# A change to a kernel

A Trainium2 kernel in raw Bass for eight cores. Each change is traced through the code before it is run; then its result is given, and at the end why.

## The inputs

From the reference program:

~~~python
D_MODEL = 1024
BATCH = 4
SEQ = 4096
DEPTH = 1
DEC_BATCH = 32
DEC_SEQ = 8
PAST_LEN = 8192
PAGE_SIZE = 128
N_DA_HEADS = 4
DA_DK = 64
DA_DV = 128
DA_WIDTH = N_DA_HEADS * DA_DV
QK_WIDTH = N_DA_HEADS * 2 * DA_DK
N_SG_GROUPS = 4
SG_CH = (D_MODEL - DA_WIDTH) // N_SG_GROUPS
SG_WIDTH = N_SG_GROUPS * SG_CH
CHUNK = 128
IN_WIDTH = 2 * QK_WIDTH + DA_WIDTH + 2 * SG_WIDTH
MIX_WIDTH = DA_WIDTH + SG_WIDTH
N_BUCKETS = 32
MAX_DISTANCE = 128
Q_BLOCK = 128
N_EXPERT_GROUPS = 4
EXPERTS_PER_GROUP = 4
N_EXPERTS = N_EXPERT_GROUPS * EXPERTS_PER_GROUP
TOP_K_IN_GROUP = 2
D_EXPERT = 512
N_MOD = 6
EPS = 1e-6
def setup_inputs(seed: int = 0) -> dict:
    key = jax.random.key(seed)
    ks = jax.random.split(key, 32)
    n_pages = PAST_LEN // PAGE_SIZE
    n_pool = (DEC_BATCH * n_pages * 5) // 4
    f32 = jnp.float32
    def nrm(k, shape, s):
        return jax.random.normal(k, shape, f32) * s
    page_table = jax.random.permutation(ks[6], n_pool)[:DEC_BATCH * n_pages]
    page_table = page_table.reshape(DEC_BATCH, n_pages).astype(jnp.int32)
    return {
        'x_prompt': nrm(ks[0], (BATCH, SEQ, D_MODEL), 1.0),
        'x_sample': nrm(ks[1], (DEC_BATCH, DEC_SEQ, D_MODEL), 1.0),
        'c_prompt': nrm(ks[2], (BATCH, D_MODEL), 1.0),
        'c_sample': nrm(ks[3], (DEC_BATCH, D_MODEL), 1.0),
        'cache_k': nrm(ks[4], (n_pool, DEPTH, PAGE_SIZE, N_DA_HEADS, 2 * DA_DK), 1.0),
        'cache_v': nrm(ks[5], (n_pool, DEPTH, PAGE_SIZE, N_DA_HEADS, DA_DV), 1.0),
        'page_table': page_table,
        'w_ada': nrm(ks[7], (DEPTH, D_MODEL, N_MOD * D_MODEL), 0.5 * D_MODEL ** -0.5),
        'b_ada': nrm(ks[8], (DEPTH, N_MOD * D_MODEL), 0.01),
        'w_in': nrm(ks[9], (DEPTH, D_MODEL, IN_WIDTH), D_MODEL ** -0.5),
        'w_o': nrm(ks[10], (DEPTH, MIX_WIDTH, D_MODEL), MIX_WIDTH ** -0.5),
        'lam_q1': nrm(ks[11], (DEPTH, DA_DK), 0.1),
        'lam_k1': nrm(ks[12], (DEPTH, DA_DK), 0.1),
        'lam_q2': nrm(ks[13], (DEPTH, DA_DK), 0.1),
        'lam_k2': nrm(ks[14], (DEPTH, DA_DK), 0.1),
        'g_subln': 1.0 + nrm(ks[15], (DEPTH, DA_DV), 0.02),
        'rel_bias': nrm(ks[16], (N_BUCKETS, N_DA_HEADS), 0.5),
        'g_sg_ln': 1.0 + nrm(ks[17], (DEPTH, N_SG_GROUPS, SG_CH), 0.02),
        'b_sg_ln': nrm(ks[18], (DEPTH, N_SG_GROUPS, SG_CH), 0.02),
        'w_s': nrm(ks[19], (DEPTH, N_SG_GROUPS, CHUNK, CHUNK), CHUNK ** -0.5),
        'b_s': 1.0 + nrm(ks[20], (DEPTH, N_SG_GROUPS, CHUNK), 0.1),
        'w_rg': nrm(ks[21], (DEPTH, D_MODEL, N_EXPERT_GROUPS), D_MODEL ** -0.5),
        'b_rg': nrm(ks[22], (DEPTH, N_EXPERT_GROUPS), 0.01),
        'w_re': nrm(ks[23], (DEPTH, D_MODEL, N_EXPERTS), D_MODEL ** -0.5),
        'b_re': nrm(ks[24], (DEPTH, N_EXPERTS), 0.01),
        'w_gate': nrm(ks[25], (DEPTH, N_EXPERTS, D_MODEL, D_EXPERT), D_MODEL ** -0.5),
        'w_up': nrm(ks[26], (DEPTH, N_EXPERTS, D_MODEL, D_EXPERT), D_MODEL ** -0.5),
        'w_down': nrm(ks[27], (DEPTH, N_EXPERTS, D_EXPERT, D_MODEL), D_EXPERT ** -0.5),
        'g_final': 1.0 + nrm(ks[28], (D_MODEL,), 0.02),
    }
~~~

## The kernel

This version passes the check below. Parts that the changes do not touch are left out, as marked.

~~~python
import numpy as np
import concourse.bass as bass
import concourse.mybir as mybir
F32 = mybir.dt.float32
BF16 = mybir.dt.bfloat16
I32 = mybir.dt.int32
AF = mybir.ActivationFunctionType
ALU = mybir.AluOpType
AX = mybir.AxisListType
_ESZ = {}
def _esz(dt):
    s = str(dt)
# ... lines 13 to 22 left out
def box(ap):
# ... lines 24 to 27 left out
    off = ap.offset
# ... lines 29 to 31 left out
    if tn.startswith('PSum'):
        f0 = (off % dims[0][0]) * esz
        end = f0 + (sum((c - 1) * abs(s) for s, c in dims[1:]) + 1) * esz
# ... lines 35 to 59 left out
class Prog:
# ... lines 61 to 113 left out
    def mm(self, out, lhsT, rhs, start=True, stop=True, **kw):
        return self._add('pe', 'c', lambda e: e.matmul(out, lhsT, rhs, start=start, stop=stop, **kw),
                         [lhsT, rhs], [out])
    def tr(self, out, in_, ident):
        return self._add('pe', 'c', lambda e: e.transpose(out, in_, ident), [in_, ident], [out])
    def act(self, out, in_, func, bias=0.0, scale=1.0, accum_out=None):
        rd = [in_]
        if not isinstance(bias, (int, float)):
            rd.append(bias)
        if not isinstance(scale, (int, float)):
            rd.append(scale)
        kw = {}
        if accum_out is not None:
            kw['accum_out'] = accum_out
        return self._add('act', 'c', lambda e: e.activation(out, in_, func, bias=bias, scale=scale, **kw),
                         rd, [out, accum_out])
    def ts(self, eng, out, in0, s1, s2=None, op0=ALU.mult, op1=None, accum_out=None):
        rd = [in0]
        if not isinstance(s1, (int, float)):
            rd.append(s1)
        if s2 is not None and not isinstance(s2, (int, float)):
            rd.append(s2)
        kw = {}
        if op1 is not None:
            kw['op1'] = op1
        if accum_out is not None:
            kw['accum_out'] = accum_out
        return self._add(eng, 'c', lambda e: e.tensor_scalar(out, in0, s1, s2, op0, **kw), rd, [out, accum_out])
    def tt(self, eng, out, in0, in1, op):
        return self._add(eng, 'c', lambda e: e.tensor_tensor(out, in0, in1, op), [in0, in1], [out])
    def stt(self, eng, out, in0, scalar, in1, op0, op1):
        rd = [in0, in1]
        if not isinstance(scalar, (int, float)):
            rd.append(scalar)
        return self._add(eng, 'c', lambda e: e.scalar_tensor_tensor(out, in0, scalar, in1, op0, op1), rd, [out])
    def copy(self, eng, out, in_):
        if eng == 'act':
            return self._add('act', 'c', lambda e: e.copy(out, in_), [in_], [out])
        return self._add(eng, 'c', lambda e: e.tensor_copy(out, in_), [in_], [out])
    def red(self, eng, out, in_, op, axis=AX.X):
        return self._add(eng, 'c', lambda e: e.tensor_reduce(out, in_, axis, op), [in_], [out])
    def recip(self, out, in_):
        return self._add('dve', 'c', lambda e: e.reciprocal(out, in_), [in_], [out])
    def memset(self, eng, ap, val):
        return self._add(eng, 'c', lambda e: e.memset(ap, val), [], [ap])
    def dma(self, q, out, in_, extra_reads=(), **kw):
        kind = 'sw' if q == 'pool' else 'dma'
        return self._add(q, kind, lambda e: e.dma_start(out=out, in_=in_, **kw), [in_] + list(extra_reads), [out])
    def custom(self, eng, kind, fn, reads, writes):
        return self._add(eng, kind, fn, reads, writes)
    def emit(self):
# ... lines 165 to 202 left out
        for op in ops:
# ... lines 204 to 217 left out
            for key, val in need.items():
# ... lines 219 to 221 left out
                op.waits.append((key, val))
                nwaits += 1
        self.stats = dict(n_ops=len(ops), n_waits=nwaits, marked=dict(cnt), n_dma=dict(di))
        import contextlib
        with contextlib.ExitStack() as st:
            esem = {}
            for e in ['pe', 'act', 'dve', 'pool']:
                for k in range((cnt.get(e, 0) + EPOCH - 1) // EPOCH + 1):
                    esem[(e, k)] = st.enter_context(nc.semaphore('es_%s_%d' % (e, k)))
# ... lines 231 to 233 left out
            def run(e, eng):
# ... lines 235 to 243 left out
                if e == 'sp':
                    for s_, o in last_on_sem.items():
                        eng.wait_ge(dsem[s_], o.semval)
# ... lines 247 to 264 left out
D = 1024
EPS = 1e-6
LAM_INIT = 0.2
NCORES = 8
NEG = -30000.0
# ... lines 270 to 273 left out
def _pblk(t, pos):
    return (t // 2) * 4 + (t % 2) + 2 * pos
NT = 48
TPS = 12
def build_program(do_sample=True):
    nc = bass.Bass("TRN2", target_bir_lowering=False)
    def din(name, shape, dt=F32):
        return nc.dram_tensor(name, list(shape), dt, kind="ExternalInput").ap()
# ... lines 282 to 307 left out
    lstr_in = din("lstr", [128, 128], BF16)
    iotab_in = din("iotab", [128, 128], BF16)
    gfin_in = din("gfin", [1, D])
    ident_in = din("ident", [128, 128], BF16)
    identf_in = din("identf", [128, 128])
    sel_in = din("sel", [5, 160])
    if do_sample:
# ... lines 315 to 324 stand in the diff
    kp = dout("kp", [2048, 512])
    vp = dout("vp", [2048, 512])
    ks = dout("ks", [32, 512])
    vso = dout("vso", [32, 512])
    sgv = dout("sgv", [32, 512])
# ... lines 330 to 334 left out
    P = Prog(nc)
    with contextlib.ExitStack() as st:
      if True:
            def sb(name, shape, dt):
                return st.enter_context(nc.sbuf_tensor("s_" + name, list(shape), dt))
            A1 = sb("A1", [128, 52480], BF16)
            A2 = sb("A2", [128, 20480], BF16)
            idb = sb("idb", [128, 128], BF16)
            idf = sb("idf", [128, 128], F32)
            onesb = sb("onesb", [128, 128], BF16)
# ... lines 345 to 355 left out
            sml = sb("sml", [128, 64], F32)
            ssb = sb("ssb", [128, 64], F32)
            xt = [sb("xt%d" % i, [128, D], F32) for i in range(2)]
            sq = sb("sq", [128, D], BF16)
            cst = sb("cst", [128, 8], F32)
            xn = [sb("xn%d" % i, [128, D], BF16) for i in range(4)]
            W3 = sb("W3", [128, 13312], BF16)
            QT = A1[:, 0:8192].rearrange("p (h t) -> p h t", h=4)
            SGT = A1[:, 8192:16384].rearrange("p (g t) -> p g t", g=4)
# ... lines 365 to 371 stand in the diff
            SH2 = [A1[:, 16384 + i * 2048:16384 + (i + 1) * 2048].bitcast(F32) for i in range(4)]
            h2b = [A1[:, 24576 + i * 1024:24576 + (i + 1) * 1024] for i in range(2)]
            WST = [A1[:, i * 12288:(i + 1) * 12288] for i in range(4)]
            WIN = A2[:, 0:20480].rearrange("p (k n) -> p k n", k=8)
            WO = A2[:, 0:8192].rearrange("p (k n) -> p k n", k=8)
            RTALL = A2[:, 16384:16384 + 2048].bitcast(F32)
# ... lines 378 to 381 left out
            vst = W3[:, 5120:6144].bitcast(F32)
            k16 = W3[:, 6144:6656]
            uT = W3[:, 6656:7680].rearrange("p (g t) -> p g t", g=4)
            vln = W3[:, 7680:8704].bitcast(F32)
            vlb = W3[:, 8704:9216]
            sqv = W3[:, 9216:10240].bitcast(F32)
            gtmp = W3[:, 10240:11264].bitcast(F32)
# ... lines 389 to 396 stand in the diff
            x1b = W3[:, 2048:4096].bitcast(F32)
            xnf = W3[:, 4096:6144].bitcast(F32)
            tmpf = W3[:, 6144:8192].bitcast(F32)
            xg = [W3[:, i * 1024:(i + 1) * 1024] for i in range(3)]
            xT = [W3[:, 3072 + i * 1024:3072 + (i + 1) * 1024].rearrange("p (k t) -> p k t", k=8) for i in range(2)]
            hrow = [W3[:, 5120 + i * 512:5120 + (i + 1) * 512] for i in range(2)]
            hTt = [W3[:, 6144 + i * 512:6144 + (i + 1) * 512].rearrange("p (f t) -> p f t", f=4) for i in range(2)]
            silt = [W3[:, 7168 + i * 1024:7168 + (i + 1) * 1024].bitcast(F32) for i in range(2)]
            yst = [W3[:, 9216 + i * 2048:9216 + (i + 1) * 2048].bitcast(F32) for i in range(2)]
            pall = st.enter_context(nc.psum_tensor("pb", [128, 4096], F32))
            pb = [pall[:, i * 512:(i + 1) * 512] for i in range(8)]
            pbi = [0]
            nbanks = [8]
            def nextbank():
                b = pb[pbi[0] % nbanks[0]]
                pbi[0] += 1
                return b
# ... lines 414 to 427 left out
            def pcopy(eng, out, in_):
                if eng == 'act':
                    P.act(out, in_, AF.Copy)
                else:
                    P.copy(eng, out, in_)
# ... lines 433 to 453 left out
            neglam = sml[:, 5:6]
            P.ts('dve', sml[:, 9:10], sml[:, 8:9], 1.0 - LAM_INIT, None, op0=ALU.mult)
            gsubc = sml[:, 9:10]
# ... lines 457 to 466 left out
            scs = xt[1][0:5, :]
            P.act(scs, cint, AF.Silu)
            b0 = nextbank()
            for kc in range(8):
                P.tr(b0[:, kc * 5:(kc + 1) * 5], scs[:, kc * 128:(kc + 1) * 128], idf[0:5, 0:5])
            scT = sq[:, 0:40].rearrange("p (k r) -> p k r", k=8)
# ... lines 473 to 478 stand in the diff
                P.dma('pool', wa, w_ada[:, n * 256:(n + 1) * 256].rearrange("(k p) n -> p k n", p=128))
                P.dma('sp', bac[0:5, 0:256], b_ada[:, n * 256:(n + 1) * 256].to_broadcast([5, 256]))
                bk = nextbank()
                for kc in range(8):
                    P.mm(bk[0:5, 0:256], scT[:, kc, :], wa[:, kc, :], start=(kc == 0), stop=(kc == 7))
# ... lines 484 to 512 left out
            for i in range(5):
                for h in range(4):
                    col = (i * 4 + h) * 128
# ... lines 516 to 527 left out
            def ln_groups(ps, rows, out_f32, out_bf):
# ... lines 529 to 532 left out
                pv = ps.rearrange("p (g c) -> p g c", g=4)
# ... lines 534 to 547 left out
                P.copy('dve', out_bf, out_f32)
            nbanks[0] = 7
            bNorm = pb[7]
            def prepass(e):
# ... lines 552 to 557 stand in the diff
                for i in range(n // 128):
                    for h in range(4):
                        c = col + i * 4 + h
                        P.mm(bNorm[:, c:c + 1], v[:, h, i * 128:(i + 1) * 128], onesb[:, 0:1])
            for g in range(8):
# ... lines 563 to 577 left out
                for j in range(4):
                    pblk = g * 4 + j
# ... lines 580 to 601 left out
                for hh in range(2):
                    bk = nextbank()
                    for h2 in range(2):
                        h = hh * 2 + h2
                        for dk in range(8):
                            P.mm(bk[:, h2 * 256:(h2 + 1) * 256], WIN[:, dk, h * 128:(h + 1) * 128], hT[:, dk, 0:256],
                                 start=(dk == 0), stop=(dk == 7))
# ... lines 609 to 615 stand in the diff
                        gi = hh * 2 + h2
                        for dk in range(8):
                            P.mm(bk[:, h2 * 256:(h2 + 1) * 256], WIN[:, dk, 1536 + gi * 128:1536 + (gi + 1) * 128], hT[:, dk, 0:256],
                                 start=(dk == 0), stop=(dk == 7))
                    pcopy(evac_eng(), uT[:, hh * 2:hh * 2 + 2, :], bk[:].rearrange("p (h t) -> p h t", h=2))
# ... lines 621 to 644 left out
            SK = sb("SK", [128, 4, 32], BF16)
            SVs = [xn[1 + s_ // 2][0:8, (s_ % 2) * 512:(s_ % 2 + 1) * 512] for s_ in range(4)]
            SQ = sb("SQ", [128, 4, 32], BF16)
# ... lines 648 to 681 left out
            for dk in range(8):
                P.mm(bk[0:32, :], hT[:, dk, 0:32], WIN[:, dk, 2048:2560], start=(dk == 0), stop=(dk == 7))
            ln_groups(bk[0:32, :], 32, vln[0:32, :], vlb[0:32, :])
            P.dma('sp', sgv, vln[0:32, :])
            bk2 = nextbank()
            for gi in range(4):
# ... lines 688 to 695 stand in the diff
            bk = nextbank()
# ... lines 697 to 774 stand in the diff
                for half in range(2):
                    bk = nextbank()
                    for fc in range(8):
                        P.mm(bk[0:rows, :], mT_chunks[fc], WO[:, fc, half * 512:(half + 1) * 512], start=(fc == 0), stop=(fc == 7))
# ... lines 779 to 805 left out
            lstr = A1[:, 32768:32896]
            iotab = A1[:, 32896:33024]
            P.dma('sp', rc, rconst_in)
            P.dma('sp', lstr, lstr_in)
            P.dma('sp', iotab, iotab_in)
            for t in range(16):
# ... lines 812 to 965 stand in the diff
            gfinA = xn[0][:].bitcast(F32)
            gfinB = xn[1][:].bitcast(F32)
            P.dma('sp', gfinA, gfin_in[:, 0:512].to_broadcast([128, 512]))
            P.dma('sp', gfinB, gfin_in[:, 512:1024].to_broadcast([128, 512]))
            RB = A2[:, 0:8192]
            HL = A1[:, 26624:26624 + 34 * 2 * NT].rearrange("p (i k t) -> p i k t", k=2, t=NT)
            routed = router(P, LG, RW, RB, HL, rc, lstr, iotab, onesb, nextbank)
            w1, w2, slots, tok, widx = routed
            def gather(dst, table, col, skip):
                kw = dict(bounds_check=2047, oob_is_err=False) if skip else {}
                P.custom('pool', 'sw',
                         lambda e: e.indirect_dma_start(out=dst, out_offset=None, in_=table,
                                                        in_offset=bass.IndirectOffsetOnAxis(ap=col, axis=0), **kw),
                         [col, table], [dst])
# ... lines 980 to 985 left out
            def x_turn(i):
                bv = banks['X'][0][:].bitcast(BF16)
# ... lines 988 to 999 left out
            def h_turn(i):
                bv = banks['H'][0][:].bitcast(BF16)
# ... lines 1002 to 1039 left out
            FB = [[A1[:, (j * 5 + k) * 2048:(j * 5 + k + 1) * 2048].bitcast(F32) for k in range(5)] for j in range(3)]
# ... lines 1041 to 1046 left out
            def finalize(blk):
                rows = 128 if blk < 16 else 32
                Gt = G2p if blk < 16 else G2s
                y1, y2, xb, t_, o_ = [a_[0:rows, :] for a_ in FB[blk % 3]]
# ... lines 1051 to 1072 left out
def router(P, LG, RW, RB, hl, rc, lstr, iotab, onesb, nextbank):
    B = 17
    at = [0]
# ... lines 1076 to 1129 left out
    P.mm(Rv, lstr, M, start=True, stop=False)
# ... lines 1131 to 1140 left out
    tiles = buf(16)
# ... lines 1142 to 1148 left out
    pos = buf(B * 16).rearrange("p (b e) -> p b e", e=16)
# ... lines 1150 to 1162 left out
    same = buf(NT)
# ... lines 1164 to 1194 left out
def _t5_bucket_np(n):
    n = np.maximum(n, 0)
    nf = np.maximum(n, 1).astype(np.float32)
    large = 16 + (np.log(nf / 16) / np.log(128 / 16) * 16).astype(np.int32)
    large = np.minimum(large, 31)
    return np.where(n < 16, n, large)
_CACHE = {}
DO_SAMPLE = True
def kernel(x_prompt, x_sample, c_prompt, c_sample, cache_k, cache_v, page_table,
# ... lines 1204 to 1206 left out
    A = lambda a: np.ascontiguousarray(np.asarray(a))
    x_prompt = A(x_prompt); x_sample = A(x_sample)
    rel_bias = A(rel_bias)
# ... lines 1210 to 1212 left out
    nc, P = _CACHE[key]
# ... lines 1214 to 1261 left out
    shared = dict(
        w_ada=A(w_ada)[0], b_ada=A(b_ada), w_in=A(w_in)[0], w_o=A(w_o)[0], lam4=lam4,
        gsub=np.ascontiguousarray(A(g_subln).reshape(128, 1)),
        b31=np.ascontiguousarray(rel_bias[31:32, :]),
        gsg=A(g_sg_ln).reshape(1, 512), bsg=A(b_sg_ln).reshape(1, 512),
        wsT=wsT, tril=tril, wsS=wsS, trilS=trilS, bs=bs0.reshape(1, 512), bsS=bsS,
        wr=wr, br=br, w_exp=w_exp, rconst=rconst, lstr=lstr, iotab=iotab,
        gfin=A(g_final).reshape(1, D), ident=ident, identf=identf, sel=sel,
    )
# ... lines 1271 to 1291 stand in the diff
        b, cpar = c // 2, c % 2
        order = []
        for g in range(8):
            order += [_own_block(cpar, 2 * g), _own_block(cpar, 2 * g + 1),
                      _partner_block(cpar, 2 * g), _partner_block(cpar, 2 * g + 1)]
        xb = x_prompt[b].reshape(32, 128, D)
# ... lines 1298 to 1312 left out
        m.update(xp=xpc, xs=np.ascontiguousarray(x_sample[4 * c:4 * c + 4].reshape(32, D)), cin=cinc, biasg=bg, maskg=mg)
# ... lines 1314 to 1340 left out
~~~

## The check

Each version is built for the chip and then run in the instruction-level simulator with its race detector on. The run must end, and the outputs must be finite and agree with the reference within bounds. A version can fail by a data race, a semaphore race, a deadlock, NaN or inf, wrong values, a read of memory that it has not written, or a refusal by the build. The simulator fills memory that was never written with NaN and refuses most reads of bytes that still belong to an earlier tile. The race detector takes semaphore waits and drains, with what follows from them, as order. Queue order serves between TensorE's matmuls and transposes, except in the row-tile case below; on another engine it does not order a compute instruction's write after an earlier compute instruction's read, whatever the distance. It also counts as data races, when nothing orders them, two engines on one PSUM bank and 32-partition quadrant, reads included; two matmuls from different row tiles of one tiling mode into one bank and quadrant; and two Pool instructions in which different Q7 cores both read or both write the same 16 partitions, the cores being counted from each operand's start partition. A wait on an engine's compute instruction covers its earlier compute instructions. Most reads of SBUF or PSUM bytes last written under another tensor's name are refused, padding included.

## Change 1, to the kernel above

~~~diff
--- before.py
+++ after.py
@@ -315,10 +315,11 @@
         cache_k = din("cache_k", [2560 * 128, 512])
         cache_v = din("cache_v", [2560 * 128, 512])
         pt_in = din("pt", [128, 64], I32)
-        sbias_in = din("sbias", [128, 136])
-        smask_in = din("smask", [128, 136])
-        sb31_in = din("sb31", [128, 1])
-        dsel_in = din("dsel", [128, 64])
+        sbias_in = din("sbias", [128, 256])
+        snew_in = din("snew", [8, 128])
+        sb31_in = din("sb31", [1, 64])
+        dsel_in = din("dsel", [64, 64])
+        blk_in = din("blkm", [32, 512], BF16)
         pidx_in = din("pidx", [128, 1])
     yp = dout("yp", [2048, D])
     ys = dout("ys", [32, D])
@@ -365,7 +366,6 @@
             KT = A1[:, 16384:32768].rearrange("p (h t) -> p h t", h=4)
             VS = A1[:, 32768:49408].rearrange("p (b h c) -> p b h c", b=32, h=4)
             TAIL = A1[:, 49408:52480].bitcast(F32)
-            AO = A2[:, 8192:16384].rearrange("p (t h c) -> p t h c", t=16, h=4)
             gsgB = TAIL[:, 0:512]
             bsgB = TAIL[:, 512:1024]
             bsB = TAIL[:, 1024:1536]
@@ -389,8 +389,13 @@
             wach = [W3[:, 4096 + i * 2048: 4096 + (i + 1) * 2048].rearrange("p (k n) -> p k n", k=8) for i in range(2)]
             mrow = W3[:, 0:512].bitcast(F32)
             bac = W3[:, 512:1024].bitcast(F32)
-            PT = [W3[:, i * 1024:(i + 1) * 1024].rearrange("p (m q) -> p m q", m=2) for i in range(6)]
-            ep = [W3[:, 6144 + i * 512:6144 + (i + 1) * 512].bitcast(F32) for i in range(8)]
+            PT = [W3[:, i * 1024:(i + 1) * 1024].rearrange("p (m q) -> p m q", m=4) for i in range(4)]
+            gt_b = [W3[:, 4096 + i * 2048:4096 + (i + 1) * 2048].rearrange("p (r d) -> p r d", r=4) for i in range(2)]
+            epo = [W3[:, 8192 + i * 256:8192 + (i + 1) * 256].bitcast(F32) for i in range(8)]
+            epe = [W3[:, 10240 + i * 16:10240 + (i + 1) * 16].bitcast(F32) for i in range(8)]
+            epa = [W3[:, 10368 + i * 516:10368 + (i + 1) * 516].bitcast(F32) for i in range(2)]
+            ept = W3[:, 11400:11656].bitcast(F32)
+            epq = W3[:, 11656:11912].bitcast(F32)
             aoT = [W3[:, 8192 + i * 512:8192 + (i + 1) * 512].rearrange("p (h t) -> p h t", h=4) for i in range(2)]
             nsq = W3[:, 11264:13312]
             h2Tf = W3[:, 0:2048].bitcast(F32).rearrange("p (k t) -> p k t", k=8)
@@ -473,6 +478,7 @@
             P.copy('dve', scT, b0[:, 0:40].rearrange("p (k r) -> p k r", k=8))
             selt = sml[0:5, 16:16 + 0]
             selsb = sb("selsb", [5, 160], F32)
+            SMB = sb("SMB", [32, 512], BF16)
             P.dma('sp', selsb[:], sel_in)
             for n in range(24):
                 wa = wach[n % 2]
@@ -552,6 +558,7 @@
                 P.dma('pool', wbscr[e * 128:(e + 1) * 128, :].rearrange("p (a b) -> p a b", a=6),
                       w_exp[e * 128:(e + 1) * 128, :].rearrange("p (a b) -> p a b", a=6),
                       extra_reads=[KT[:, 3, (e % 8) * 512:(e % 8 + 1) * 512]])
+            ppi = [0]
             def norms(src, t0, n, col):
                 v = nsq[:, 0:4 * n].rearrange("p (h t) -> p h t", h=4)
                 P.tt('dve', v, src[:, :, t0:t0 + n], src[:, :, t0:t0 + n], ALU.mult)
@@ -609,7 +616,11 @@
                     pcopy(evac_eng(), QT[:, hh * 2:hh * 2 + 2, t0:t0 + 256], bk[:].rearrange("p (h t) -> p h t", h=2))
                 norms(KT, g * 512, 512, g * 16)
                 norms(QT, t0, 256, 128 + g * 8)
-                prepass(g)
+                prepass(ppi[0])
+                ppi[0] += 1
+                if g % 2:
+                    prepass(ppi[0])
+                    ppi[0] += 1
                 for hh in range(2):
                     bk = nextbank()
                     for h2 in range(2):
@@ -688,8 +699,6 @@
                 P.mm(bk2[:, gi * 32:(gi + 1) * 32], vlb[0:32, gi * 128:(gi + 1) * 128], wtsS[0:32, gi, :])
             P.tt('dve', gtmp[:, 0:128], bk2[:, 0:128], bsSB[:], ALU.add)
             P.tt('dve', SGS[:], gtmp[:, 0:128].rearrange("p (g t) -> p g t", g=4), uT[:, :, 0:32], ALU.mult)
-            for e in range(8, 16):
-                prepass(e)
             mx = sscols(4)
             P.red('dve', mx[:, 0:1], bNorm[:, 0:128], ALU.max)
             P.red('dve', mx[:, 1:2], bNorm[:, 128:192], ALU.max)
@@ -697,78 +706,246 @@
             P.tr(bk[0:2, 0:128], mx[:, 0:2], idf[:])
             P.red('dve', cst[0:2, 1:2], bk[0:2, 0:128], ALU.max)
             P.ts('dve', cst[0:2, 2:3], cst[0:2, 1:2], -1.02 / 16.0, None, op0=ALU.mult)
-            P.memset('dve', cst[0:2, 3:4], 1.0)
+            P.memset('dve', cst[:, 3:4], 1.0)
             bk = nextbank()
             P.mm(bk[:, 0:1], cst[0:2, 3:4].to_broadcast([2, 128]), cst[0:2, 2:3])
             negC = cst[:, 4:5]
             P.copy('dve', negC, bk[:, 0:1])
             units = []
-            for c in range(4):
+            for c in range(8):
                 for h in range(4):
-                    for u in range(4 * c + 4):
+                    for u in range(2 * c + 2):
+                        sp_list = []
                         for pos in range(2):
-                            sp_list = []
-                            if u >= 4 * c:
-                                sp_list.append(((u - 4 * c) * 128, 1 + u % 2 if pos else 0))
-                            if pos == 0 and 4 * c <= u + 1 < 4 * c + 4:
-                                sp_list.append(((u + 1 - 4 * c) * 128, 3 + (u + 1) % 2))
-                            units.append((c, h, u, pos, sp_list))
+                            if u >= 2 * c:
+                                sp_list.append((pos, (u - 2 * c) * 128, 1 + u % 2 if pos else 0))
+                            if pos == 0 and 2 * c <= u + 1 < 2 * c + 2:
+                                sp_list.append((pos, (u + 1 - 2 * c) * 128, 3 + (u + 1) % 2))
+                        units.append((c, h, u, sp_list))
             def s_stage(j):
-                c, h, u, pos, sp_list = units[j]
-                pblk, col0 = _pblk(u, pos), max(u - 4 * c, 0) * 128
-                ps_ = pall[:, (j % 2) * 1024:(j % 2 + 1) * 1024].rearrange("p (m q) -> p m q", m=2)
-                pt_ = PT[j % 6]
-                for m in range(2):
-                    P.mm(ps_[:, m, col0:512], KT[m * 64:(m + 1) * 64, h, pblk * 128:(pblk + 1) * 128],
-                         QT[m * 64:(m + 1) * 64, h, c * 512 + col0:(c + 1) * 512])
-                P.act(pt_[:, :, col0:512], ps_[:, :, col0:512], AF.Exp, bias=negC, scale=0.125)
-                for (a, idx) in sp_list:
-                    P.tt('dve', pt_[:, :, a:a + 128], pt_[:, :, a:a + 128],
+                c, h, u, sp_list = units[j]
+                col0 = max(u - 2 * c, 0) * 128
+                ps_ = pall[:, (j % 2) * 1024:(j % 2 + 1) * 1024].rearrange("p (m q) -> p m q", m=4)
+                pt_ = PT[j % 4]
+                for pos in range(2):
+                    pblk = _pblk(u, pos)
+                    for m in range(2):
+                        P.mm(ps_[:, m * 2 + pos, col0:256], KT[m * 64:(m + 1) * 64, h, pblk * 128:(pblk + 1) * 128],
+                             QT[m * 64:(m + 1) * 64, h, c * 256 + col0:(c + 1) * 256])
+                P.act(pt_[:, :, col0:256], ps_[:, :, col0:256], AF.Exp, bias=negC, scale=0.125)
+                for (pos, a, idx) in sp_list:
+                    pv = pt_[:, :, a:a + 128].rearrange("p (m s) q -> p m s q", m=2)[:, :, pos, :]
+                    P.tt('dve', pv, pv,
                          EB[:, idx, h:h + 1, :].to_broadcast([128, 2, 128]), ALU.mult)
             epi = [0]
             def epilogue(c, h, qb):
-                acc = pb[4 + qb][:, 0:258].rearrange("p (m x) -> p m x", m=2)
-                t_, o_ = ep[(epi[0] % 4) * 2][:, 0:128], ep[(epi[0] % 4) * 2][:, 128:256]
-                q_ = ep[(epi[0] % 4) * 2 + 1][:, 0:128]
-                e_ = ep[(epi[0] % 4) * 2 + 1][:, 128:136]
+                k = epi[0]
                 epi[0] += 1
+                av = epa[k % 2]
+                P.copy('dve', av[:, 0:258], pb[4 + qb][:, 0:258])
+                acc = av[:, 0:258].rearrange("p (m x) -> p m x", m=2)
+                o_, e_ = epo[k % 8], epe[k % 8]
                 P.recip(e_[:, 0:2], acc[:, :, 128])
                 P.tt('dve', e_[:, 2:3], e_[:, 1:2], neglam, ALU.mult)
-                P.ts('dve', t_, acc[:, 0, 0:128], e_[:, 0:1], None, op0=ALU.mult)
-                P.stt('dve', o_, acc[:, 1, 0:128], e_[:, 2:3], t_, ALU.mult, ALU.add)
-                P.tt('dve', q_, o_, o_, ALU.mult)
-                P.red('dve', e_[:, 3:4], q_, ALU.add)
+                P.ts('dve', ept, acc[:, 0, 0:128], e_[:, 0:1], None, op0=ALU.mult)
+                P.stt('dve', o_, acc[:, 1, 0:128], e_[:, 2:3], ept, ALU.mult, ALU.add)
+                P.tt('dve', epq, o_, o_, ALU.mult)
+                P.red('dve', e_[:, 3:4], epq, ALU.add)
                 P.ts('dve', e_[:, 4:5], e_[:, 3:4], 1.0 / 128, EPS, op0=ALU.mult, op1=ALU.add)
                 P.tt('pool', e_[:, 5:6], e_[:, 4:5], cst[:, 0:1], ALU.pow)
-                return (AO[:, c * 4 + qb, h, :], o_, e_[:, 5:6])
+                t = c * 2 + qb
+                return (QT[:, h, t * 128:(t + 1) * 128], o_, e_[:, 5:6])
             def scale_out(item):
                 P.ts('dve', item[0], item[1], item[2], None, op0=ALU.mult)
             late = []
             def av_stage(j):
-                c, h, u, pos, sp_list = units[j]
-                pblk, r = _pblk(u, pos), max(u - 4 * c, 0)
-                first = (u == 0 and pos == 0)
-                pt_ = PT[j % 6]
-                for qb in range(r, 4):
+                c, h, u, sp_list = units[j]
+                r = max(u - 2 * c, 0)
+                pt_ = PT[j % 4]
+                for qb in range(r, 2):
                     acc = pb[4 + qb]
-                    end = (u == 4 * c + qb and pos == 1)
-                    for m in range(2):
-                        P.mm(acc[:, m * 129:(m + 1) * 129], pt_[:, m, qb * 128:(qb + 1) * 128], VS[:, pblk, h, 0:129],
-                             start=(first and m == 0), stop=(end and m == 1))
-                if late:
-                    scale_out(late.pop(0))
-                if u >= 4 * c and pos == 1:
-                    late.append(epilogue(c, h, r))
+                    for pos in range(2):
+                        pblk = _pblk(u, pos)
+                        for m in range(2):
+                            P.mm(acc[:, m * 129:(m + 1) * 129], pt_[:, m * 2 + pos, qb * 128:(qb + 1) * 128],
+                                 VS[:, pblk, h, 0:129], start=(u == 0 and pos == 0 and m == 0),
+                                 stop=(u == 2 * c + qb and pos == 1 and m == 1))
+                if u >= 2 * c:
+                    late.append((j + 4, epilogue(c, h, r)))
+                while late and late[0][0] <= j:
+                    scale_out(late.pop(0)[1])
+            SAO = sb("SAO", [128, 4, 32], BF16)
+            def sample_steps():
+                S_all = A2[:, 0:8192].bitcast(F32).rearrange("p (t c) -> p t c", c=64)
+                gt_f = [A2[:, 8192 + i * 4096:8192 + (i + 1) * 4096].bitcast(F32) for i in range(3)]
+                KTp = [A1[:, 49408 + i * 1024:49408 + (i + 1) * 1024].rearrange("p (x t) -> p x t", x=8) for i in range(2)]
+                SBT = xn[0][:, 0:512].bitcast(F32).rearrange("p (r c) -> p r c", r=4)
+                SBN = xn[0][:, 512:768].bitcast(F32)
+                dsl = xn[0][:, 768:896].bitcast(F32)
+                Dm = xn[0][:, 896:960].bitcast(F32)
+                oc = xn[3][:, 512:768].bitcast(F32)
+                QB = xn[3][:, 0:256].rearrange("p (s h c) -> p s h c", s=4, h=4)
+                blkm = SMB[0:32, :]
+                tmp = [xt[0][:, i * 512:(i + 1) * 512] for i in range(2)]
+                MXP = xt[1][:, 0:512].rearrange("p (t c) -> p t c", c=64)
+                mx, MB, Snew, dg, b31r, oq = [xt[1][:, 512 + i * 64:576 + i * 64] for i in range(6)]
+                osb = xt[1][:, 896:1024]
+                sm2 = sml[:, 24:40]
+                Pn = xn[3][:, 256:320]
+                idx = xn[3][:, 320:448].bitcast(I32)
+                ptb = xn[3][:, 768:896].bitcast(I32)
+                ck4 = cache_k.rearrange("(a r) d -> a (r d)", r=4)
+                cv4 = cache_v.rearrange("(a r) d -> a (r d)", r=4)
+                P.dma('sp', ptb, pt_in)
+                P.dma('sp', sm2[:, 0:1], pidx_in)
+                P.dma('sp', b31r, sb31_in.to_broadcast([128, 64]))
+                P.dma('sp', SBT.rearrange("p r c -> p (r c)"), sbias_in)
+                P.dma('sp', SBN[0:8, :], snew_in)
+                P.dma('sp', dsl[0:64, :], dsel_in)
+                P.dma('sp', blkm, blk_in)
+                P.ts('dve', idx, ptb, 32.0, sm2[:, 0:1], op0=ALU.mult, op1=ALU.add)
+                bb = b31r.rearrange("p (a c) -> p a c", a=1)
+                P.tt('dve', SBT, SBT, bb.to_broadcast([128, 4, 64]), ALU.subtract)
+                P.tt('dve', SBN[0:8, 0:64], SBN[0:8, 0:64], b31r[0:8, :], ALU.subtract)
+                P.tt('dve', SBN[0:8, 0:64], SBN[0:8, 0:64], SBN[0:8, 64:128], ALU.add)
+                P.stt('dve', Dm[0:64, :], dsl[0:64, 32:64], neglam[0:64, :], dsl[0:64, 0:32], ALU.mult, ALU.add)
+                P.memset('dve', QB, 0.0)
+                P.memset('dve', Snew, -1e30)
+                for h in range(4):
+                    P.copy('dve', QB[0:64, :, h, 0:8], SQ[0:64, h, :].rearrange("p (s q) -> p s q", s=4))
+                    P.copy('dve', QB[64:128, :, h, 8:16], SQ[64:128, h, :].rearrange("p (s q) -> p s q", s=4))
+                bK, bS = pb[6], pb[7]
+                groups = [(t, s_ * 16 + G) for s_ in range(4) for t in (ck4, cv4) for G in range(16)]
+                def gather(n):
+                    if n >= len(groups):
+                        return
+                    table, col = groups[n]
+                    dst = gt_f[n % 3]
+                    off = bass.IndirectOffsetOnAxis(ap=idx[:, col:col + 1], axis=0)
+                    P.custom('pool', 'sw',
+                             lambda e: e.indirect_dma_start(out=dst, out_offset=None, in_=table, in_offset=off),
+                             [idx[:, col:col + 1]], [dst])
+                def cast(n):
+                    if n >= len(groups):
+                        return
+                    P.copy('dve', gt_b[n % 2], gt_f[n % 3].rearrange("p (r d) -> p r d", r=4))
+                    gather(n + 3)
+                for n in range(3):
+                    gather(n)
+                yield 0.0
+                cast(0)
+                gn = 0
+                for s_ in range(4):
+                    for k in range(33):
+                        if k < 32:
+                            if k % 2 == 0:
+                                cast(gn + 1)
+                            gb = gt_b[gn % 2]
+                            bkv = bK[:].bitcast(BF16)
+                            for x in range(8):
+                                P.tr(bkv[:, x * 128:(x + 1) * 128],
+                                     gb[:, (k % 2) * 2 + x // 4, (x % 4) * 128:(x % 4 + 1) * 128], idb[:])
+                            pcopy('act' if k % 2 else 'dve', KTp[k % 2], bkv.rearrange("p (x t) -> p x t", x=8))
+                            gn += k % 2
+                        if k >= 1:
+                            q = k - 1
+                            for x in range(8):
+                                o = (q % 4) * 128 + x * 16
+                                P.mm(bS[:, o:o + 16], KTp[q % 2][:, x, :], QB[:, s_, x % 4, :])
+                            if q % 4 == 3:
+                                ch = q // 4
+                                Sc = S_all[:, ch * 8:(ch + 1) * 8, :]
+                                P.act(Sc, bS.rearrange("p (t c) -> p t c", c=64), AF.Copy, scale=0.125)
+                                if ch == 7:
+                                    lv = S_all[96:128, 60:64, :]
+                                    P.tt('dve', lv, lv, SBT[96:128], ALU.add)
+                                P.red('dve', MXP[:, ch, :], Sc.rearrange("p t c -> p c t"), ALU.max)
+                        yield 1.0
+                    for h in range(4):
+                        P.mm(bS[0:8, h * 16:(h + 1) * 16], SK[:, h, s_ * 8:(s_ + 1) * 8], QB[:, s_, h, :])
+                    P.act(Snew[0:8, :], bS[0:8, 0:64], AF.Copy, scale=0.125)
+                    P.tt('dve', Snew[0:8, :], Snew[0:8, :], SBN[0:8, 0:64], ALU.add)
+                    P.red('dve', mx, MXP.rearrange("p t c -> p c t"), ALU.max)
+                    P.tt('dve', mx, mx, Snew, ALU.max)
+                    yield 0.3
+                    P.tr(bK[0:64, 0:128], mx, idf[:])
+                    P.red('dve', sm2[0:64, 1:2], bK[0:64, 0:128], ALU.max)
+                    P.ts('dve', dg[0:64, :], idf[0:64, 0:64], sm2[0:64, 1:2], None, op0=ALU.mult)
+                    yield 0.3
+                    P.mm(bK[:, 0:64], cst[0:64, 3:4].to_broadcast([64, 128]), dg[0:64, :])
+                    P.copy('dve', MB, bK[:, 0:64])
+                    yield 0.3
+                    def probs(ch):
+                        Sc = S_all[:, ch * 8:(ch + 1) * 8, :]
+                        t_ = tmp[ch % 2].rearrange("p (t c) -> p t c", c=64)
+                        P.tt('dve', t_, Sc, MB.rearrange("p (a c) -> p a c", a=1).to_broadcast([128, 8, 64]), ALU.subtract)
+                        P.act(A2[:, ch * 1024:ch * 1024 + 512], tmp[ch % 2], AF.Exp)
+                    probs(0)
+                    P.tt('dve', oq[0:8, :], Snew[0:8, :], MB[0:8, :], ALU.subtract)
+                    P.act(Pn[0:8, :], oq[0:8, :], AF.Exp)
+                    yield 0.3
+                    for t in range(0, 64, 2):
+                        if t % 8 == 0 and t + 8 < 64:
+                            probs(t // 8 + 1)
+                        if t % 4 == 0:
+                            cast(gn + 1)
+                        for tt_ in (t, t + 1):
+                            o = (tt_ // 8) * 1024 + (tt_ % 8) * 64
+                            pv = A2[:, o:o + 64]
+                            P.mm(bS[0:64, :], pv, gt_b[gn % 2][:, tt_ % 4, :], start=(tt_ == 0), stop=False)
+                            P.mm(bK[0:64, 0:1], pv, onesb[:, 0:1], start=(tt_ == 0), stop=False)
+                        if t % 4 == 2:
+                            gn += 1
+                        yield 0.6
+                    P.mm(bS[0:64, :], Pn[0:8, :], SVs[s_], start=False, stop=True)
+                    P.mm(bK[0:64, 0:1], Pn[0:8, :], onesb[0:8, 0:1], start=False, stop=True)
+                    P.recip(sm2[0:64, 2:3], bK[0:64, 0:1])
+                    On = tmp[0][0:64, :]
+                    P.ts('dve', On, bS[0:64, :], sm2[0:64, 2:3], None, op0=ALU.mult)
+                    yield 0.5
+                    P.mm(bK[0:32, :], Dm[0:64, :], On)
+                    ob = tmp[1][0:32, :]
+                    P.tt('dve', ob, bK[0:32, :], blkm, ALU.mult)
+                    P.red('dve', oc[0:32, :], ob.rearrange("p (h d) -> p d h", h=4), ALU.add)
+                    P.tt('dve', osb[0:32, :], oc[0:32, :], oc[0:32, :], ALU.mult)
+                    P.red('dve', sm2[0:32, 3:4], osb[0:32, :], ALU.add)
+                    P.ts('dve', sm2[0:32, 4:5], sm2[0:32, 3:4], 1.0 / 128, EPS, op0=ALU.mult, op1=ALU.add)
+                    P.tt('pool', sm2[0:32, 5:6], sm2[0:32, 4:5], cst[0:32, 0:1], ALU.pow)
+                    yield 0.5
+                    P.ts('dve', osb[0:32, :], oc[0:32, :], sm2[0:32, 5:6], None, op0=ALU.mult)
+                    yield 0.3
+                    P.tr(bK[:, 0:32], osb[0:32, :], idf[0:32, 0:32])
+                    P.ts('dve', SAO[:, :, s_ * 8:(s_ + 1) * 8], bK[:, 0:32].rearrange("p (h q) -> p h q", h=4), gsubc, None, op0=ALU.mult)
+                    yield 0.3
+            if do_sample:
+                steps = sample_steps()
+                next(steps)
+            else:
+                P.memset('dve', SAO[:], 0.0)
+                steps = iter(())
+            STEPS_TOTAL = 4 * (33 + 1.2 + 19.2 + 1.6)
+            uw = [1.0 if u < 2 * c + 1 else 0.6 for (c, h, u, sp) in units]
+            usum, done = 0.0, 0.0
             for j in range(len(units) + 2):
                 if j < len(units):
                     s_stage(j)
+                    usum += uw[j]
+                while done < STEPS_TOTAL * usum / sum(uw):
+                    d = next(steps, None)
+                    if d is None:
+                        break
+                    done += d
                 if j >= 2:
                     av_stage(j - 2)
+            for d in steps:
+                pass
             while late:
-                scale_out(late.pop(0))
+                scale_out(late.pop(0)[1])
             nbanks[0] = 8
             for k in range(8):
                 P.dma('pool', WO[:, k, :], w_o[k * 128:(k + 1) * 128, :])
+            for e in range(12, 16):
+                prepass(e)
             def b2_block(blk, rows, mT_chunks, x_src_ap, Gt, G2unused=None):
                 xb = xt[blk % 2]
                 P.dma('sp', xb[0:rows, :], x_src_ap)
@@ -812,154 +989,11 @@
                 bk = nextbank()
                 bv = bk[:].bitcast(BF16)
                 for h in range(4):
-                    P.tr(bv[:, h * 128:(h + 1) * 128], AO[:, t, h, :], idb[:])
+                    P.tr(bv[:, h * 128:(h + 1) * 128], QT[:, h, t * 128:(t + 1) * 128], idb[:])
                 P.ts('dve', aoT[t % 2], bv[:, 0:512].rearrange("p (h t) -> p h t", h=4), gsubc, None, op0=ALU.mult)
                 chunks = [aoT[t % 2][:, h, :] for h in range(4)] + [SGT[:, g, t * 128:(t + 1) * 128] for g in range(4)]
                 prow = _pblk(t, 0) * 128
                 b2_block(t, 128, chunks, xp[prow:prow + 128, :], G1p)
-            SAO = sb("SAO", [128, 4, 32], BF16)
-            if do_sample:
-                S_all = A1[:, 33792:33792 + 16400].bitcast(F32)
-                Pm = A1[:, 0:8200]
-                gt_f = [W3[:, i * 4096:(i + 1) * 4096].bitcast(F32).rearrange("p (r d) -> p r d", r=4) for i in range(2)]
-                gt_b = [W3[:, 8192 + i * 2048: 8192 + (i + 1) * 2048].rearrange("p (r d) -> p r d", r=4) for i in range(2)]
-                KTp = [A2[:, 8192 + i * 512: 8192 + (i + 1) * 512].rearrange("p (h t) -> p h t", h=4) for i in range(2)]
-                PTp = [A2[:, 9216 + i * 128: 9216 + (i + 1) * 128] for i in range(2)]
-                idx = A2[:, 9472:9600].bitcast(I32)
-                ptb = A2[:, 9984:10112].bitcast(I32)
-                SBT = A2[:, 10496:10768].bitcast(F32)
-                smk = A2[:, 10768:11040].bitcast(F32)
-                dsl = A2[:, 11040:11168].bitcast(F32)
-                Dm = A2[:, 11168:11232].bitcast(F32)
-                On = A2[:, 11232:11488].bitcast(F32)
-                osb = A2[:, 11488:11744].bitcast(F32)
-                PTn = A2[:, 11744:11872]
-                sm2 = A2[:, 11872:11936].bitcast(F32)
-                QB = xn[3][:, 0:512].rearrange("p (s h c) -> p s h c", s=4, h=4)
-                ck4 = cache_k.rearrange("(a r) d -> a (r d)", r=4)
-                cv4 = cache_v.rearrange("(a r) d -> a (r d)", r=4)
-                P.dma('sp', ptb, pt_in)
-                P.dma('sp', sm2[:, 0:1], pidx_in)
-                P.dma('sp', sm2[:, 1:2], sb31_in)
-                P.dma('sp', SBT, sbias_in)
-                P.dma('sp', smk, smask_in)
-                P.dma('sp', dsl, dsel_in)
-                P.ts('dve', idx, ptb, 32.0, sm2[:, 0:1], op0=ALU.mult, op1=ALU.add)
-                P.ts('dve', SBT, SBT, sm2[:, 1:2], None, op0=ALU.subtract)
-                P.tt('dve', SBT, SBT, smk, ALU.add)
-                P.stt('dve', Dm, dsl[:, 32:64], neglam, dsl[:, 0:32], ALU.mult, ALU.add)
-                P.memset('dve', QB, 0.0)
-                for h in range(4):
-                    P.copy('dve', QB[0:64, :, h, 0:8], SQ[0:64, h, :].rearrange("p (s q) -> p s q", s=4))
-                    P.copy('dve', QB[64:128, :, h, 8:16], SQ[64:128, h, :].rearrange("p (s q) -> p s q", s=4))
-                nbanks[0] = 7
-                bO = pb[7]
-                def gather(dst, table, col):
-                    off = bass.IndirectOffsetOnAxis(ap=idx[:, col:col + 1], axis=0)
-                    P.custom('pool', 'sw',
-                             lambda e: e.indirect_dma_start(out=dst, out_offset=None, in_=table, in_offset=off),
-                             [idx[:, col:col + 1]], [dst])
-                def tp(h):
-                    return dict(tile_position=(0, 96)) if h == 3 else {}
-                gi = [0]
-                ki2 = [0]
-                for s_ in range(4):
-                    ktps = {}
-                    bSs = {}
-                    cur = {}
-                    def k_stage(t):
-                        G, r = t // 4, t % 4
-                        if r == 0:
-                            gf = gt_f[gi[0] % 2]
-                            gb = gt_b[gi[0] % 2]
-                            gi[0] += 1
-                            gather(gf.rearrange("p r d -> p (r d)"), ck4, s_ * 16 + G)
-                            P.copy('dve', gb, gf)
-                            cur['b'] = gb
-                        gb = cur['b']
-                        ktp = KTp[ki2[0] % 2]
-                        ki2[0] += 1
-                        bkT = nextbank()
-                        bkv = bkT[:].bitcast(BF16)
-                        for h in range(4):
-                            P.tr(bkv[:, h * 128:(h + 1) * 128], gb[:, r, h * 128:(h + 1) * 128], idb[:])
-                        P.act(ktp, bkv[:, 0:512].rearrange("p (h t) -> p h t", h=4), AF.Copy)
-                        ktps[t] = ktp
-                    def sc_stage(t):
-                        G, r = t // 4, t % 4
-                        ktp = ktps.pop(t)
-                        if r == 0:
-                            bSs[G] = nextbank()
-                        bS_ = bSs[G]
-                        for h in range(4):
-                            P.mm(bS_[32 * h:32 * h + 32, r * 128:(r + 1) * 128], QB[:, s_, h, :], ktp[:, h, :], **tp(h))
-                        if r == 3:
-                            P.act(S_all[:, G * 512:(G + 1) * 512], bS_[:], AF.Copy, scale=0.125)
-                            del bSs[G]
-                    k_stage(0)
-                    for t in range(1, 64):
-                        k_stage(t)
-                        sc_stage(t - 1)
-                    sc_stage(63)
-                    bS = nextbank()
-                    for h in range(4):
-                        P.mm(bS[32 * h:32 * h + 32, 0:8], QB[:, s_, h, :], SK[:, h, s_ * 8:(s_ + 1) * 8], **tp(h))
-                    P.act(S_all[:, 8192:8200], bS[:, 0:8], AF.Copy, scale=0.125)
-                    lastv = S_all[:, 7680:8192].rearrange("p (r c) -> p r c", r=4)[:, :, 96:128]
-                    P.tt('dve', lastv, lastv, SBT[:, 0:128].rearrange("p (r c) -> p r c", r=4), ALU.add)
-                    P.tt('dve', S_all[:, 8192:8200], S_all[:, 8192:8200], SBT[:, 128:136], ALU.add)
-                    P.red('dve', sm2[:, 4:5], S_all, ALU.max)
-                    P.ts('dve', sm2[:, 5:6], sm2[:, 4:5], -1.0, None, op0=ALU.mult)
-                    P.act(Pm, S_all, AF.Exp, bias=sm2[:, 5:6], scale=1.0, accum_out=sm2[:, 6:7])
-                    P.recip(sm2[:, 7:8], sm2[:, 6:7])
-                    pv = {}
-                    def p_stage(t):
-                        G, r = t // 4, t % 4
-                        if r == 0:
-                            gf = gt_f[gi[0] % 2]
-                            gb = gt_b[gi[0] % 2]
-                            gi[0] += 1
-                            gather(gf.rearrange("p r d -> p (r d)"), cv4, s_ * 16 + G)
-                            P.copy('dve', gb, gf)
-                            cur['b'] = gb
-                        gb = cur['b']
-                        ptp = PTp[ki2[0] % 2]
-                        ki2[0] += 1
-                        bP = nextbank()
-                        bPv = bP[:].bitcast(BF16)
-                        P.tr(bPv[:, 0:128], Pm[:, t * 128:(t + 1) * 128], idb[:])
-                        P.act(ptp, bPv[:, 0:128], AF.Copy)
-                        pv[t] = (ptp, gb, r)
-                    def av2_stage(t):
-                        ptp, gb, r = pv.pop(t)
-                        for h in range(4):
-                            P.mm(bO[32 * h:32 * h + 32, 0:128], ptp[:, 32 * h:32 * h + 32], gb[:, r, h * 128:(h + 1) * 128],
-                                 start=(t == 0), stop=False, **tp(h))
-                    p_stage(0)
-                    for t in range(1, 64):
-                        p_stage(t)
-                        av2_stage(t - 1)
-                    av2_stage(63)
-                    bP = nextbank()
-                    bPv = bP[:].bitcast(BF16)
-                    P.tr(bPv[0:8, 0:128], Pm[:, 8192:8200], idb[:])
-                    P.act(PTn[0:8, :], bPv[0:8, 0:128], AF.Copy)
-                    for h in range(4):
-                        P.mm(bO[32 * h:32 * h + 32, 0:128], PTn[0:8, 32 * h:32 * h + 32], SVs[s_][:, h * 128:(h + 1) * 128],
-                             start=False, stop=True, **tp(h))
-                    P.ts('dve', On, bO[:, 0:128], sm2[:, 7:8], None, op0=ALU.mult)
-                    bC = nextbank()
-                    P.mm(bC[0:32, 0:128], Dm, On)
-                    P.act(sq[0:32, 0:128], bC[0:32, 0:128], AF.Square, accum_out=sm2[0:32, 8:9])
-                    P.act(sm2[0:32, 9:10], sm2[0:32, 8:9], AF.Sqrt, bias=EPS, scale=1.0 / 128)
-                    P.recip(sm2[0:32, 10:11], sm2[0:32, 9:10])
-                    P.ts('dve', osb[0:32, :], bC[0:32, 0:128], sm2[0:32, 10:11], None, op0=ALU.mult)
-                    bT = nextbank()
-                    P.tr(bT[:, 0:32], osb[0:32, :], idf[0:32, 0:32])
-                    P.ts('dve', SAO[:, :, s_ * 8:(s_ + 1) * 8], bT[:, 0:32].rearrange("p (h q) -> p h q", h=4), gsubc, None, op0=ALU.mult)
-                nbanks[0] = 8
-            else:
-                P.memset('dve', SAO[:], 0.0)
             chunks = [SAO[:, h, :] for h in range(4)] + [SGS[:, g, :] for g in range(4)]
             P.memset('dve', LG[:, 16, :], 0.0)
             b2_block(16, 32, chunks, xs, G1s)
@@ -1271,21 +1305,21 @@
     if DO_SAMPLE:
         shared['cache_k'] = A(cache_k).reshape(2560 * 128, 512)
         shared['cache_v'] = A(cache_v).reshape(2560 * 128, 512)
-        pp = np.arange(128)
-        hh = pp // 32
-        q_of = (pp % 32) % 8
-        cc = np.arange(136)
-        kk_of = (np.minimum(cc, 127) % 32) * 4 + np.minimum(cc, 127) // 32
-        dist_s = np.where(cc[None, :] < 128, 128 + q_of[:, None] - kk_of[None, :], q_of[:, None] - (cc[None, :] - 128))
-        shared['sbias'] = np.ascontiguousarray(rel_bias[_t5_bucket_np(dist_s), hh[:, None]]).astype(f32)
-        shared['smask'] = np.where(dist_s >= 0, 0.0, NEG).astype(f32)
-        shared['sb31'] = np.ascontiguousarray(rel_bias[31, hh][:, None]).astype(f32)
-        dsel = np.zeros((128, 64), f32)
+        qc = np.arange(64) % 8
+        hc = np.arange(64) // 16
+        tok_of = (np.arange(128) % 32)[:, None, None] * 4 + np.arange(4)[None, :, None]
+        shared['sbias'] = np.ascontiguousarray(rel_bias[_t5_bucket_np(128 + qc - tok_of), hc]).astype(f32).reshape(128, 256)
+        dn = qc[None, :] - np.arange(8)[:, None]
+        shared['snew'] = np.ascontiguousarray(np.concatenate(
+            [rel_bias[_t5_bucket_np(dn), hc[None, :]], np.where(dn >= 0, 0.0, NEG)], axis=1)).astype(f32)
+        shared['sb31'] = np.ascontiguousarray(rel_bias[31, hc][None]).astype(f32)
+        dsel = np.zeros((64, 64), f32)
         for h in range(4):
             for q in range(8):
-                dsel[h * 32 + q, h * 8 + q] = 1.0
-                dsel[h * 32 + 8 + q, 32 + h * 8 + q] = 1.0
+                dsel[h * 16 + q, h * 8 + q] = 1.0
+                dsel[h * 16 + 8 + q, 32 + h * 8 + q] = 1.0
         shared['dsel'] = dsel
+        shared['blkm'] = (np.arange(32)[:, None] // 8 == np.arange(512)[None, :] // 128).astype(ml_dtypes.bfloat16)
         shared['pidx'] = (np.arange(128) % 32).astype(f32).reshape(128, 1)
     in_maps = []
     for c in range(NCORES):
~~~

### Trace

1. The hunks in order.
 - Inputs: `sbias` [128,256], `snew` [8,128], `sb31` [1,64], `dsel` [64,64] and `blkm` [32,512] bf16. `smask` goes.
 - `AO` is removed.
 - W3 is re-cut into `PT`, `gt_b`, `epo`, `epe`, `epa`, `ept`, `epq`.
 - A new tensor `SMB` [32,512].
 - `prepass` is paced by `ppi`, and its last four calls move behind attention.
 - `cst[:, 3:4]` is set on all partitions.
 - Attention uses 256-query chunks (banks 0-3 scores, 4-5 accumulators), and its output goes into `QT`.
 - Sample decode becomes the generator `sample_steps`, on banks 6 and 7, A2, xt, xn and A1[49408:51456].
 - b2 transposes `QT`. The old sample block goes.
 - The host builds the new tables.

2. Tables. `din` and `shared` agree on `snew`, `sb31`, `dsel`, `blkm` and on `sbias` (128,4,64)→(128,256). `_t5_bucket_np(128 + qc - tok_of)` is (128,4,64) and broadcasts with `hc` (64). The import of `ml_dtypes` is in no printed line. `idx` stays below 2560·32 = 81920, the row count of `ck4`.

3. W3 in bf16 columns: `PT` 0-4096, `gt_b` 4096-8192, `epo` 8192-10240, `epe` to 10368, `epa` 10368+2·516 = 11400, `ept` to 11656, `epq` to 11912. The limit is 13312 and nothing overlaps. `nsq` and `aoT` overlap these only in other phases. A2: `S_all` 0-8192, `gt_f` 8192+3·4096 = 20480, exactly the end. `KTp` ends at 51456, over `gsgB` and `bsgB`, last used by `ln_groups` before attention. `SMB` adds 1024 bytes per partition; the full total cannot be formed from the printed lines.

4. xn and xt. xn[0]: `SBT` 0-512, `SBN` to 768, `dsl` to 896, `Dm` to 960. xn[3]: `QB` 0-256, `Pn` to 320, `idx` to 448, `oc` 512-768, `ptb` to 896. `SVs` sits in xn[1] and xn[2], untouched. xt[1]: `MXP` 512 floats, six of 64 to 896, `osb` to 1024. All disjoint.

5. Prepass indices: g=0 gives 0; g=1 gives 1,2; g=2 gives 3; g=3 gives 4,5; then 6; 7,8; 9; 10,11. With `range(12, 16)` all sixteen run once. At g=1, e=2 names KT columns 1024-1536, unwritten so far. Is that a read of unwritten memory? `extra_reads` only joins the dependency list; `dma_start` gets `in_=in_`, the expert weights. It closes there: only an ordering edge is lost.

6. Score banks. `ps_[:, m * 2 + pos, ...]` is column (2m+pos)·256, so m=0 has the first bank of the pair and m=1 the second. Could row tiles 0 and 64 meet in one bank? j even gives banks 0/1, j odd 2/3, always by m. They do not. Every unit covers columns 128-256 of each block, so each matmul overlaps the Exp read from two units earlier and gets its dependency.

7. Units. c=0: u=0 (col0 0) and u=1 (col0 128). c=3: u=0..7, diagonal from u=6. c=7: u=0..15. Masks: pos 0 at u takes index 0, pos 1 takes 1+u%2, and pos 0 of u takes 3+(u+1)%2 for query u+1, as before. At u=2c-1, `a`=0 and col0=0. The view `(m s)` with `[:, :, pos, :]` selects blocks pos and 2+pos, the layout the scores have.

8. Accumulators. `start` is set only at u=0, pos=0, m=0; the Trainium skill's PSUM page says this clears the bank's bits, so the m=1 half at columns 129-258 overwrites first and adds later. Close is at u=2c+qb, pos 1. The epilogue copies columns 0-258; the next head's first matmul writes 0-129, overlapping that read, and TensorE order holds the rest behind it.

9. Does the in-place output destroy queries? (c,h,qb=0) is written to QT columns c·256..+128 four units after u=2c. The only later unit of that chunk and head is u=2c+1 with col0=128, and its `s_stage` is issued earlier. No other chunk reads those columns. At most five items wait in `late` while `epo`/`epe` rotate by 8; c=0 makes one per unit, so eight suffice. b2 reads queries on partitions, as `AO` had.

10. Group rotation. Setup: gathers 0,1,2, then `cast(0)` issues gather 3 into gt_f[0] after its read. k=0 casts 1 into gt_b[1] while gt_b[0] is transposed; k=2, gn=1, casts 2 into gt_b[0], whose transposes are already issued. k=30, gn=15, casts 16, the first V group. After k=31 gn=16; t=0 casts 17 and reads gt_b[0]. t=60 has gn=31 and casts 32, the next K group. The last `cast(128)` returns. `groups` has K then V per sample, so tables and columns match.

11. Scores. Transpose x takes row (k%2)·2+x//4, head x%4. `o = (q % 4) * 128 + x * 16` gives tile 2q+x//4, column h·16. At q=3 ch=0; at q=31 ch=7, where partitions 96-127 and tiles 60-63 are page 63, matching tok = (p%32)·4+r. Both DVE inputs of that add start at partition 96, so they share a quadrant. All of `S_all` and `MXP` is written before it is read.

12. Maximum. `Snew` is filled with -1e30 on 128 partitions, then rows 0-7 are set. `mx` is full, its transpose fills bK[0:64,0:128], and ones times the diagonal gives each column's maximum on every partition. `cst[0:64,3:4]` is written by the widened memset. Every product is of finite numbers, so no NaN.

13. Does Exp overwrite scores still needed? Chunk ch occupies A2 1024ch..+1024. `probs` moves it into `tmp` first and writes only 1024ch..+512; the matmul offset `(tt_ // 8) * 1024 + (tt_ % 8) * 64` reads exactly that. `probs(t//8+1)` is issued a chunk ahead.

14. Banks 6 and 7 in the value phase. bS[0:64] and bK[0:64,0:1] each start at tt_=0, and no other instruction writes those banks until the K=8 closing matmuls. Those use rows 0-7, against full-height K=128 matmuls; are these two row tiles of one mode? They differ in row count, so they are not. The K=64 matmuls into bK also begin at row 0. Each following writer overlaps the last read: MB copy 0:64 against column 0, recip against bK[0:32,:], the SAO read 0:32 against the next transpose. bS is read by ACT or DVE with a PE write in between, so no unordered reader pair.

15. Tail. `Dm` [64,32] folds h·16+q and h·16+8+q (times `neglam`) into h·8+q; `blkm` keeps that head's 128 columns and the reduce sums h. The operands of the fold are both fp32. The tensor_tensor takes one PSUM input, within the one-PSUM-input rule. pow uses rows 0-31 on Pool with all SBUF operands. The SAO view (h q) matches.

16. Instruction order. Generator steps are appended in sequence, and each printed dependency points to an earlier operation. The body of `emit`, which turns them into waits, is left out. `next(steps)` performs setup, and `for d in steps` drains the rest before `WO` is loaded over `S_all`. The yields sum to 55 per sample, as in `STEPS_TOTAL`.

17. Weighing. No step leads to a failure. The riskiest new access is the write of attention output into `QT`, closed by col0=128 in unit u=2c+1 and the delay of four. Next is the single bank bK shared by transposes, sums and the final fold, closed by the overlapping footprints. What stays open is unprinted: the exact SBUF total and the tracker's handling of same-engine reuse of `ept` and `epq`. The forecast is that the version passes.

Verdict before the run: it passes the check (chance of passing: 84 in 100).

### Result

The version passed the check. It also gave the right result on a Trainium2 chip.

## Why change 1 passed

A near version failed with a data race:

~~~text
PsumBankConflict: PSUM bank conflict (core 0): PE WRITE(pb) and the earlier PE WRITE(pb) both use PSUM bank 0, partitions 0-31, and nothing orders them: the earlier instruction is PE instruction #2163 and engine PE is only synchronized with PE instructions through #2161. PSUM collision: two Tensor Engine matmuls from different row tiles (stationary operands at SBUF partitions 0 and 64, tiling mode 64x128) write the same PSUM bank quadrant (partitions 0-127 and 0-127) without ordering. The PE array runs different row tiles of one tiling mode concurrently; on trn2 this is NRT error 1004 (PSUM_COLLISION) at 4 or more fp32 columns per matmul and silently wrong sums at 1-2 columns.
[cut]
~~~

From that version to this one:

~~~diff
--- before.py
+++ after.py
@@ -731,9 +731,10 @@
                     pblk = _pblk(u, pos)
                     for m in range(2):
-                        P.mm(ps_[:, pos * 2 + m, col0:256], KT[m * 64:(m + 1) * 64, h, pblk * 128:(pblk + 1) * 128],
+                        P.mm(ps_[:, m * 2 + pos, col0:256], KT[m * 64:(m + 1) * 64, h, pblk * 128:(pblk + 1) * 128],
                              QT[m * 64:(m + 1) * 64, h, c * 256 + col0:(c + 1) * 256])
                 P.act(pt_[:, :, col0:256], ps_[:, :, col0:256], AF.Exp, bias=negC, scale=0.125)
                 for (pos, a, idx) in sp_list:
-                    P.tt('dve', pt_[:, pos * 2:pos * 2 + 2, a:a + 128], pt_[:, pos * 2:pos * 2 + 2, a:a + 128],
+                    pv = pt_[:, :, a:a + 128].rearrange("p (m s) q -> p m s q", m=2)[:, :, pos, :]
+                    P.tt('dve', pv, pv,
                          EB[:, idx, h:h + 1, :].to_broadcast([128, 2, 128]), ALU.mult)
             epi = [0]
@@ -767,5 +768,5 @@
                         pblk = _pblk(u, pos)
                         for m in range(2):
-                            P.mm(acc[:, m * 129:(m + 1) * 129], pt_[:, pos * 2 + m, qb * 128:(qb + 1) * 128],
+                            P.mm(acc[:, m * 129:(m + 1) * 129], pt_[:, m * 2 + pos, qb * 128:(qb + 1) * 128],
                                  VS[:, pblk, h, 0:129], start=(u == 0 and pos == 0 and m == 0),
                                  stop=(u == 2 * c + qb and pos == 1 and m == 1))
~~~

The easiest place to break is the pair of half-height score matmuls in `s_stage`. `KT[m * 64:(m + 1) * 64, ...]` puts m=0 on the row tile at partition 0 and m=1 on the one at 64, and nothing waits between them. The passing line writes `ps_[:, m * 2 + pos, col0:256]`. A block is 256 fp32 columns, so m=0 fills blocks 0 and 1 (one bank) and m=1 fills blocks 2 and 3 (the next). A later unit on the same pair keeps that split.

The near version wrote `pos * 2 + m`. For pos 0, blocks 0 and 1 then held m=0 and m=1, both in the first bank. The message names exactly that: bank 0, stationary operands at partitions 0 and 64, mode 64x128, PE synchronized only through #2161 while the earlier write is #2163. The pair is likely pos 0, m=0 and m=1 of an even unit.

The deciding rule is in the message and in the Trainium skill's PSUM page: different row tiles of one tiling mode may not write one bank and quadrant at once, and queue order does not help. The mask view `[:, :, pos, :]` and the `av_stage` operand `pt_[:, m * 2 + pos, ...]` follow the new layout, so each probability block still meets its own V block and accumulator half.

The trace in hindsight. The forecast was right. Step 6 decided it: it asked whether row tiles 0 and 64 could meet in one bank and closed that with column (2m+pos)·256; step 7 checked the mask view against the same layout. Step 17 ranked the `QT` write and bank bK as riskiest, while the near run shows the score banks were the tight spot. Steps 3 and 16 rested on left-out lines: the SBUF total and the body of `emit`; step 2 on an unprinted import of `ml_dtypes`. The passing build and run settle the space and the import, and, for the simulator, the reuse of `ept` and `epq`. The chip run gave the right result for this version; no chip run of the near version is shown.

To carry over. When matmuls with 64-row operands at partitions 0 and 64 are repacked into shared PSUM banks, compute each output's bank from its block index and confirm that the two row tiles never share one without a wait; then check that every reader uses the same index order.
